# A change to a kernel

A Trainium2 kernel in raw Bass for eight cores. Each change is traced through the code before it is run; then its result is given, and at the end why.

## The inputs

From the reference program:

~~~python
D_MODEL = 1024
BATCH = 16
SEQ = 2048
DEPTH = 4
N_MIXERS = 3
D_FF = 4 * D_MODEL
N_GROUPS = 4
GROUP_DIM = D_MODEL // N_GROUPS
POOL_WINDOWS = (2, 4, 8, 16)
CONV_WIDTH = 31
CONV_PAD = CONV_WIDTH // 2
D_CONV = D_MODEL
NORM_EPS = 1e-6
LN_EPS = 1e-5
RES_SCALE = (2 * DEPTH) ** -0.5
kernel_name = 'hybrid_pool_conv_fourier_encoder'
def setup_inputs(seed: int = 0) -> dict:
    key = jax.random.key(seed)
    keys = iter(jax.random.split(key, 64))
    f32 = jnp.float32
    def dense(shape, fan_in, scale=1.0):
        return jax.random.normal(next(keys), shape, f32) * (scale * fan_in ** -0.5)
    def gain(n):
        return 1.0 + 0.02 * jax.random.normal(next(keys), (n,), f32)
    def bias(n):
        return 0.02 * jax.random.normal(next(keys), (n,), f32)
    inp = {'x': jax.random.normal(next(keys), (BATCH, SEQ, D_MODEL), f32)}
    def mlp_params(i):
        inp[f'l{i}_norm_mlp'] = gain(D_MODEL)
        inp[f'l{i}_mlp_up'] = dense((D_MODEL, D_FF), D_MODEL)
        inp[f'l{i}_mlp_down'] = dense((D_FF, D_MODEL), D_FF, RES_SCALE)
    def pool_params(i):
        inp[f'l{i}_norm_mix'] = gain(D_MODEL)
        inp[f'l{i}_pool_w_in'] = dense((D_MODEL, D_MODEL), D_MODEL)
        inp[f'l{i}_pool_w_group'] = dense((N_GROUPS, GROUP_DIM, GROUP_DIM), GROUP_DIM)
        inp[f'l{i}_pool_scale'] = gain(D_MODEL)
        inp[f'l{i}_pool_w_out'] = dense((D_MODEL, D_MODEL), D_MODEL, RES_SCALE)
        mlp_params(i)
    def conv_params(i):
        inp[f'l{i}_norm_mix'] = gain(D_MODEL)
        inp[f'l{i}_conv_w_in'] = dense((D_MODEL, 2 * D_CONV), D_MODEL)
        inp[f'l{i}_conv_dw'] = dense((CONV_WIDTH, D_CONV), CONV_WIDTH)
        inp[f'l{i}_conv_dw_bias'] = bias(D_CONV)
        inp[f'l{i}_conv_ln_g'] = gain(D_CONV)
        inp[f'l{i}_conv_ln_b'] = bias(D_CONV)
        inp[f'l{i}_conv_w_out'] = dense((D_CONV, D_MODEL), D_CONV, RES_SCALE)
        mlp_params(i)
    def fourier_params(i):
        inp[f'l{i}_norm_mix'] = gain(D_MODEL)
        inp[f'l{i}_fourier_w_in'] = dense((D_MODEL, D_MODEL), D_MODEL)
        inp[f'l{i}_fourier_w_out'] = dense((D_MODEL, D_MODEL), D_MODEL, RES_SCALE)
        mlp_params(i)
    pool_params(0)
    conv_params(1)
    fourier_params(2)
    pool_params(3)
    inp['final_norm'] = gain(D_MODEL)
    return inp
~~~

## The kernel

This version passes the check below. Parts that the changes do not touch are left out, as marked.

~~~python
import math
import numpy as np
import ml_dtypes
import concourse.bass as bass
import concourse.mybir as mybir
from concourse.bass_utils import run_bass_kernel_spmd
F32 = mybir.dt.float32
BF16 = mybir.dt.bfloat16
AF = mybir.ActivationFunctionType
ALU = mybir.AluOpType
POOL_WINDOWS = (2, 4, 8, 16)
CONV_W = 31
CONV_PAD = 15
NORM_EPS = 1e-6
LN_EPS = 1e-5
TT = 512
GRAN = 256
class Cfg:
    def __init__(self, S=2048, D=1024, FF=4096, NSEQ=2, kinds=("pool", "conv", "four", "pool"),
                 layer_ids=None, final=True, SL=512, arena_bytes=220160, dma_scratch=8192):
        self.S, self.D, self.FF, self.NSEQ = S, D, FF, NSEQ
        self.kinds = tuple(kinds)
        self.layer_ids = tuple(layer_ids) if layer_ids is not None else tuple(range(len(kinds)))
        self.final = final
        self.DC = D // 128
        self.GC = self.DC // 4
        self.DG = D // 4
        self.NT = S // TT
        self.TC = S // 128
        self.SL = SL
        self.arena_bytes = arena_bytes
        self.dma_scratch = dma_scratch
        assert D % 512 == 0 and S % TT == 0 and FF % SL == 0 and self.TC % 2 == 0
def vec_layout(cfg):
    lay, off = {}, 0
    def put(name, n):
        nonlocal off
        lay[name] = off
        off += n
    DC = cfg.DC
    for kind, li in zip(cfg.kinds, cfg.layer_ids):
# ... lines 42 to 52 left out
def weight_names(cfg):
    names = []
    for kind, li in zip(cfg.kinds, cfg.layer_ids):
        if kind == "pool":
            names += [(f"l{li}_pool_w_in", (cfg.D, cfg.D)), (f"l{li}_pool_w_gt", (128, 4 * cfg.GC * cfg.DG)),
                      (f"l{li}_pool_w_out", (cfg.D, cfg.D))]
        elif kind == "conv":
            names += [(f"l{li}_conv_w_in", (cfg.D, 2 * cfg.D)), (f"l{li}_conv_w_out", (cfg.D, cfg.D)),
                      (f"l{li}_conv_wsel", (128, cfg.D // 16 * 40))]
        else:
            names += [(f"l{li}_fourier_w_in_t", (cfg.D, cfg.D)), (f"l{li}_fourier_w_out_perm", (cfg.D, cfg.D)),
                      (f"l{li}_fourier_w_out_x", (128, cfg.D))]
        names += [(f"l{li}_mlp_up", (cfg.D, cfg.FF)), (f"l{li}_mlp_down", (cfg.FF, cfg.D))]
    return names
def pack_vecs(cfg, inputs):
    lay, nv = vec_layout(cfg)
    DC = cfg.DC
    V = np.zeros((128, nv), np.float32)
    def colmajor(v):
        return np.asarray(v, np.float32).reshape(DC, 128).T
    for name, off in lay.items():
# ... lines 74 to 89 left out
def const_tables(cfg):
# ... lines 91 to 96 left out
    DG, GC, S, TC, NT = cfg.DG, cfg.GC, cfg.S, cfg.TC, cfg.NT
# ... lines 98 to 111 left out
    def trig(f, tt_, kk):
        return f(2.0 * np.pi * ((np.outer(tt_, kk) % S).astype(np.float64)) / S)
# ... lines 114 to 119 left out
    def chunks(x):
        return x.reshape(x.shape[0] // 128, 128, x.shape[1]).transpose(1, 0, 2).reshape(128, -1)
# ... lines 122 to 124 left out
class Op:
    __slots__ = ("eng", "build", "deps", "signal", "count", "chan", "group", "seq", "waits", "gend")
class Prog:
    ENG = ("pe", "act", "dve", "pool", "sp")
    def __init__(self):
        self.ops = {e: [] for e in self.ENG}
        self.lastw = {}
        self.readers = {}
        self.chan_ops = {}
        self.gcache = {}
        self.seq = 0
# ... lines 136 to 138 left out
        dims = ap.ap
        key = (ap.tensor.name, ap.offset, dims, str(ap.dtype))
# ... lines 141 to 145 left out
        off = ap.offset % pstep if pstep > 0 else ap.offset
# ... lines 147 to 163 left out
    def add(self, eng, build, reads=(), writes=(), chan=None, group=None):
        op = Op()
        op.eng, op.build, op.chan, op.group, op.signal = eng, build, chan, group, False
        op.seq = self.seq
        self.seq += 1
        deps = {}
        def dep(d):
            if d is None:
                return
            if d.chan is None and d.eng == "pe" and eng == "pe" and chan is None:
                return
            if chan is not None and d.chan == chan and d.group == group:
                return
            key = ("c", d.chan) if d.chan else ("e", d.eng)
            cur = deps.get(key)
            if cur is None or d.seq > cur.seq:
                deps[key] = d
        rg = set()
        for ap in reads:
            rg.update(self.gran(ap))
        wg = set()
        for ap in writes:
            wg.update(self.gran(ap))
        for g in rg:
            dep(self.lastw.get(g))
        for g in wg:
            dep(self.lastw.get(g))
            rd = self.readers.get(g)
            if rd:
                for r in rd.values():
                    dep(r)
        mykey = ("c", chan) if chan else ("e", eng)
        for g in rg:
            if g not in wg:
                self.readers.setdefault(g, {})[mykey] = op
        for g in wg:
            self.lastw[g] = op
            self.readers[g] = {}
        op.deps = list(deps.values())
        for d in op.deps:
            d.signal = True
        self.ops[eng].append(op)
        if chan:
            self.chan_ops.setdefault(chan, []).append(op)
        return op
    def finalize(self):
# ... lines 210 to 225 left out
        for e in self.ENG:
            waited = {}
            for op in self.ops[e]:
                w = []
                for d in op.deps:
                    if d.chan:
                        key, val = ("c", d.chan), d.gend
                    else:
                        key, val = ("e", d.eng), d.count
                    if waited.get(key, 0) < val:
                        waited[key] = val
                        w.append((key, val))
                op.waits = w
    def sem_keys(self):
        keys = [("e", e) for e in self.ENG if any(o.chan is None for o in self.ops[e])]
        keys += [("c", ch) for ch in self.chan_ops]
        return keys
    def emit(self, block, sems, final_waits):
        attr = {"pe": "tensor", "act": "scalar", "dve": "vector", "pool": "gpsimd", "sp": "sync"}
        for e in self.ENG:
            ops = self.ops[e]
            if not ops:
                continue
            def body(eng, ops=ops, e=e):
                for op in ops:
                    for key, val in op.waits:
                        eng.wait_ge(sems[key], val)
                    ins = op.build(eng)
                    if op.chan:
                        ins.then_inc(sems[("c", op.chan)], 16)
                    elif op.signal:
                        ins.then_inc(sems[("e", e)], 1)
                if e == "sp":
                    for key, val in final_waits:
                        eng.wait_ge(sems[key], val)
            getattr(block, attr[e])(body)
def al(x, a=GRAN):
    return (x + a - 1) // a * a
class Rot:
    def __init__(self, items):
        self.items = list(items)
        self.i = 0
    def next(self):
        v = self.items[self.i % len(self.items)]
        self.i += 1
        return v
class Builder:
    def __init__(self, cfg):
        self.cfg = cfg
        self.P = Prog()
        self.nc = bass.Bass("TRN2", target_bir_lowering=False, dynamic_dma_scratch_size=cfg.dma_scratch)
        self.out_final = []
    def mm(self, out, lhsT, rhs, start, stop):
        self.P.add("pe", lambda e: e.matmul(out, lhsT, rhs, start=start, stop=stop),
                   reads=[lhsT, rhs], writes=[out])
    def act(self, out, in_, func, bias=None, scale=None, eng="act"):
        reads = [in_]
        kw = {}
        if bias is not None:
            kw["bias"] = bias
            if not isinstance(bias, (int, float)):
                reads.append(bias)
        if scale is not None:
            kw["scale"] = scale
            if not isinstance(scale, (int, float)):
                reads.append(scale)
        self.P.add(eng, lambda e: e.activation(out, in_, func, **kw), reads=reads, writes=[out])
    def tt(self, out, in0, in1, op, eng="dve"):
        self.P.add(eng, lambda e: e.tensor_tensor(out, in0, in1, op), reads=[in0, in1], writes=[out])
    def ts(self, out, in0, s1, op0, s2=None, op1=None, eng="dve"):
        reads = [in0] + [s for s in (s1, s2) if s is not None and not isinstance(s, (int, float))]
        if op1 is None:
            self.P.add(eng, lambda e: e.tensor_scalar(out, in0, s1, None, op0), reads=reads, writes=[out])
        else:
            self.P.add(eng, lambda e: e.tensor_scalar(out, in0, s1, s2, op0, op1), reads=reads, writes=[out])
    def scan(self, out, in0, in1):
        self.P.add("dve", lambda e: e.tensor_tensor_scan(out, in0, in1, 0.0, ALU.add, ALU.subtract),
                   reads=[in0, in1], writes=[out])
    def stt(self, out, in0, scalar, in1, op0, op1, eng="dve"):
        reads = [in0, in1] + ([] if isinstance(scalar, (int, float)) else [scalar])
        self.P.add(eng, lambda e: e.scalar_tensor_tensor(out, in0, scalar, in1, op0, op1),
                   reads=reads, writes=[out])
    def copy(self, out, in_, eng="dve"):
        if eng == "act":
            self.act(out, in_, AF.Copy)
        else:
            self.P.add(eng, lambda e: e.tensor_copy(out, in_), reads=[in_], writes=[out])
    def recip(self, out, in_):
        self.P.add("dve", lambda e: e.reciprocal(out, in_), reads=[in_], writes=[out])
    def memset(self, ap, val, eng="dve"):
        self.P.add(eng, lambda e: e.memset(ap, val), writes=[ap])
    def dma(self, q, chan, group, out, in_, **kw):
        return self.P.add(q, lambda e: e.dma_start(out=out, in_=in_, **kw), reads=[in_], writes=[out],
                          chan=chan, group=group)
    def view(self, off, dtype, dims):
        esz = 2 if dtype == BF16 else 4
        n = 1
        for d in dims:
            n *= d
        nb = n * esz
        assert off % 4 == 0 and nb % 4 == 0, (off, nb)
        assert off + nb <= self.cfg.arena_bytes, ("arena overflow", off, nb, self.cfg.arena_bytes)
        ap = self.arena[:, off // 4:(off + nb) // 4]
        if dtype != F32:
            ap = ap.bitcast(dtype)
        if len(dims) == 2:
            ap = ap.rearrange("p (a b) -> p a b", a=dims[0])
        elif len(dims) == 3:
            ap = ap.rearrange("p (a b c) -> p a b c", a=dims[0], b=dims[1])
        return ap
    def slab_plan(self):
        cfg = self.cfg
        D, DC, FF, SL = cfg.D, cfg.DC, cfg.FF, cfg.SL
        W = self.wdram
        plan = []
        ns = FF // SL
        assert ns == 8 and 2 * DC * 128 * 8 == self.W_SLOT
        def rows(ap):
            return ap.rearrange("(kc p) n -> p kc n", p=128)
        p = 0
        for q in range(cfg.NSEQ):
            for kind, li in zip(cfg.kinds, cfg.layer_ids):
                if kind == "pool":
                    win, wo = W[f"l{li}_pool_w_in"], W[f"l{li}_pool_w_out"]
                    plan.append(((q, li, "in"), p, [(0, (DC, D), rows(win))]))
                    plan.append(((q, li, "out"), 1 - p, [(0, (DC, D), rows(wo))]))
                elif kind == "conv":
                    win, wo = W[f"l{li}_conv_w_in"], W[f"l{li}_conv_w_out"]
                    hw = D // 2
                    for h in range(2):
                        plan.append(((q, li, "in", h), (p, 1 - p)[h],
                                     [(0, (DC, hw), rows(win[:, h * hw:(h + 1) * hw])),
                                      (DC * hw * 2, (DC, hw), rows(win[:, D + h * hw:D + (h + 1) * hw]))]))
                    plan.append(((q, li, "out"), p, [(0, (DC, D), rows(wo))]))
                else:
                    win, wo = W[f"l{li}_fourier_w_in_t"], W[f"l{li}_fourier_w_out_perm"]
                    plan.append(((q, li, "in"), p, [(0, (DC, D), rows(win))]))
                    plan.append(((q, li, "out"), 1 - p, [(0, (DC, D), rows(wo))]))
                if kind != "pool":
                    p = 1 - p
                up, dn = W[f"l{li}_mlp_up"], W[f"l{li}_mlp_down"]
                for s in (0, 1, 2, 3, 6, 4, 7, 5):
                    slot = s - 4 if s >= 6 else (p + s) % 2
                    plan.append(((q, li, s), slot,
                                 [(0, (DC, SL), rows(up[:, s * SL:(s + 1) * SL])),
                                  (DC * SL * 2, (SL // 128, D), rows(dn[s * SL:(s + 1) * SL, :]))]))
        self.w_free = [True] * 4
        self.w_map = {}
        return plan
    def w_issue(self):
        while self.w_issued < len(self.plan) and self.w_free[self.plan[self.w_issued][1]]:
            key, slot, pieces = self.plan[self.w_issued]
            self.w_free[slot] = False
            views = []
            for (off, dims, src) in pieces:
                dst = self.view(self.W_SLOTS[slot] + off, BF16, dims)
                views.append(dst)
                if self.w_issued == 0 and self.cfg.kinds[0] == "pool":
                    q = dims[1] // 4
                    for g in range(3, -1, -1):
                        self.dma("pool", f"wf{g}", key, dst[:, :, g * q:(g + 1) * q], src[:, :, g * q:(g + 1) * q])
                elif self.w_issued == 1:
                    self.P.add("pool", lambda e, dst=dst, src=src: e.dma_start(out=dst, in_=src),
                               reads=[src, self.X[:, :, 2 * TT:3 * TT]], writes=[dst], chan=f"w{slot}", group=key)
                else:
                    self.dma("pool", f"w{slot}", key, dst, src)
            self.w_map[key] = (slot, views)
            self.w_issued += 1
    def w_get(self, *key):
        self.w_issue()
        return self.w_map[(self.seq_i,) + key][1]
    def w_release(self, *key):
        slot, _v = self.w_map[(self.seq_i,) + key]
        self.w_free[slot] = True
        self.w_issue()
    def vcol(self, name, c, n=1):
        o = self.vlay[name] + c
        return self.VEC[:, o:o + n]
    class NormState:
        def __init__(self, gname, final=False, seq=0, late=False):
            self.gname, self.final, self.seq, self.late = gname, final, seq, late
            self.pending = None
            self.deferred = []
            self.done = set()
            self.after = None
            self.loadq = []
    def emit_pre(self, n, j):
        sl = slice(j * TT, (j + 1) * TT)
        for c in range(self.cfg.DC):
            if n.late:
                self.act(self.H[:, c, sl], self.X[:, c, sl], AF.Copy, scale=self.vcol(n.gname, c))
                self.act(self.SQT[:, c, :], self.X[:, c, sl], AF.Square)
            else:
                self.act(self.H[:, c, sl], self.X[:, c, sl], AF.Square)
        n.pending = j
    def flush_stats(self, n):
        cfg = self.cfg
        j = n.pending
        if j is None:
            return
        n.pending = None
        if n.final and n.loadq:
            self._ready(n.after, n.loadq.pop(0), False)
        sl = slice(j * TT, (j + 1) * TT)
        bank = self.rotS.next()
        for c in range(cfg.DC):
            sq = self.SQT[:, c, :] if n.late else self.H[:, c, sl]
            self.mm(bank, self.ONES, sq, c == 0, c == cfg.DC - 1)
        r = self.RT[j] if n.late else self.RS.next()
        self.act(r, bank, AF.Ln, bias=self.vcol("eps", 0), scale=1.0 / cfg.D)
        self.act(r, r, AF.Exp, scale=-0.5)
        if n.late:
            n.done.add(j)
            return
        def scale(c):
            dst = self.O[j][:, c, :] if n.final else self.H[:, c, sl]
            self.stt(dst, self.X[:, c, sl], self.vcol(n.gname, c), r, ALU.mult, ALU.mult)
            if c < cfg.DC - 1:
                return
            if n.final:
                self.out_final.append(self.dma("sp", f"out{j // 3}", ("o", n.seq, j),
                                               self.outT[n.seq][:, sl].rearrange("(c p) t -> p c t", p=128),
                                               self.O[j]))
                if n.after is not None:
                    self.load_x_tile(n.seq + 1, j)
                    n.loadq.append(j)
            n.done.add(j)
        self.dveq += [(scale, c) for c in range(cfg.DC)]
    def dve_pop(self, k=None):
        while self.dveq and k != 0:
            f, c = self.dveq.pop(0)
            f(c)
            k = None if k is None else k - 1
    def flush_post(self, n):
        self.flush_stats(n)
        self.dve_pop()
    def flush_now(self):
        self.flush_post(self.cur)
    def load_x_tile(self, s, j):
        sl = slice(j * TT, (j + 1) * TT)
        self.dma("sp", f"xin{j}", ("x", s, j), self.X[:, :, sl],
                 self.xT[s][:, sl].rearrange("(c p) t -> p c t", p=128))
    def _ready(self, n, j, drain=True):
        if n is None:
            return
        if self.h_free:
            self.flush_stats(n)
            if drain:
                self.dve_pop()
            self.emit_pre(n, j)
        else:
            n.deferred.append(j)
    def x_ready(self, j):
        self._ready(self.nxt, j)
    def drain(self, n):
        if n is None:
            return
        assert self.h_free
        while n.deferred:
            self.flush_post(n)
            self.emit_pre(n, n.deferred.pop(0))
    def need_H(self, j):
        n = self.cur
        while j not in n.done:
            assert self.h_free
            if self.dveq:
                self.dve_pop()
            elif n.pending is not None:
                self.flush_post(n)
            elif n.deferred:
                self.emit_pre(n, n.deferred.pop(0))
            else:
                raise AssertionError(("H tile never produced", j))
    def rms_stats_sq(self, j):
        raise NotImplementedError
    def proj_residual(self, wout, src_of_kc, j, nk):
        cfg = self.cfg
        sl = slice(j * TT, (j + 1) * TT)
        for oc in range(cfg.DC):
            bank = self.rotA.next()
            for kc in range(nk):
                self.mm(bank, wout[:, kc, oc * 128:(oc + 1) * 128], src_of_kc(kc), kc == 0, kc == nk - 1)
            self.tt(self.X[:, oc, sl], self.X[:, oc, sl], bank, ALU.add)
        self.x_ready(j)
    def mlp(self, li, order):
        cfg = self.cfg
        DC, SL, NT = cfg.DC, cfg.SL, cfg.NT
        FCS = SL // 128
        nslab = cfg.FF // SL
        assert nslab >= 2
        flex = self.FLEX
        A = [self.view(flex + i * FCS * TT * 2, BF16, (FCS, TT)) for i in range(2)]
# ... lines 518 to 520 left out
        last = nslab - 2
# ... lines 522 to 537 left out
        def down(i):
            s, j = steps[i]
            wd = self.w_get(li, s)[1]
            sl = slice(j * TT, (j + 1) * TT)
            a = A[i % 2]
            for dc in range(DC):
                bank = self.rotD.next()
                for fc in range(FCS):
                    self.mm(bank, wd[:, fc, dc * 128:(dc + 1) * 128], a[:, fc, :], fc == 0, fc == FCS - 1)
                self.tt(self.X[:, dc, sl], self.X[:, dc, sl], bank, ALU.add)
                self.dve_pop(1)
                if s == last and dc == 3 and self.nxt is not None:
                    self.flush_stats(self.nxt)
            if s == nslab - 1:
                self.x_ready(j)
            if (s, j) == steps[i] and (i + 1 == len(steps) or all(t[0] != s for t in steps[i + 1:])):
                self.w_release(li, s)
        up(0)
        for i in range(len(steps)):
# ... lines 557 to 559 left out
    def pool_layer(self, li):
        cfg = self.cfg
        DC, GC, DG, S, NT = cfg.DC, cfg.GC, cfg.DG, cfg.S, cfg.NT
        PL = 16
        L = PL + S + 8
        off = self.FLEX
        NU = 4
        Ub = []
        for _i in range(NU):
            Ub.append(self.view(off, F32, (L,))); off += L * 4
        assert off >= self.RT_OFF + NT * TT * 4 + DC * TT * 2
        Pm = self.view(off, BF16, (DC, S)); off += DC * S * 2
        off = self.FLEX_END - L * 4 - DC * DG * 2
        T = self.view(off, F32, (L,))
        WGT = self.view(off, F32, (DC, DG)); off += L * 4
        WGS = self.view(off, BF16, (DC, DG)); off += DC * DG * 2
        assert off <= self.FLEX_END and self.FLEX + DC * S * 2 + NU * L * 4 <= self.FLEX_END - L * 4 - DC * DG * 2
        (win,) = self.w_get(li, "in")
        (wout,) = self.w_get(li, "out")
        self.dma("sp", "wgt", (li, self.seq_i), WGT, self.wdram[f"l{li}_pool_w_gt"])
        for kc in range(DC):
            self.act(WGS[:, kc, :], WGT[:, kc, :], AF.Copy, scale=self.vcol(f"l{li}_pool_scale", kc))
        eo = self.vlay["edges"]
        chunks = [g * GC + oc for g in range(3, -1, -1) for oc in range(GC)]
        for u in Ub:
            self.memset(u[:, 0:PL], 0.0)
            self.memset(u[:, PL + S:L], 0.0)
        def stageA(i, tiles):
            ci = chunks[i]
            u = Ub[i % NU]
            for j in tiles:
                self.need_H(j)
                bank = self.rotA.next()
                for kc in range(DC):
                    self.mm(bank, win[:, kc, ci * 128:(ci + 1) * 128], self.H[:, kc, j * TT:(j + 1) * TT],
                            kc == 0, kc == DC - 1)
                self.act(u[:, PL + j * TT:PL + (j + 1) * TT], bank, AF.Copy)
        def stageB(i):
            ci = chunks[i]
            g = ci // GC
            w = POOL_WINDOWS[g]
            half = w // 2
            u = Ub[i % NU]
            if w >= 8:
                n = S + half - 1
                self.scan(T[:, 0:n], u[:, PL:PL + n], u[:, PL - 2 * half:PL - 2 * half + n])
                tw = T[:, half - 1:half - 1 + S]
            else:
                b0 = PL - half
                n = S + w - 2
                self.tt(T[:, 0:n], u[:, b0:b0 + n], u[:, b0 + 1:b0 + 1 + n], ALU.add)
                if w == 4:
                    self.tt(T[:, 0:S], T[:, 0:S], T[:, 2:2 + S], ALU.add)
                tw = T[:, 0:S]
            ee = tw.rearrange("p (a b) -> p a b", b=half)[:, 0:S // half:S // half - 1, :]
            el = self.VEC[:, eo + g * 16:eo + g * 16 + w].rearrange("p (a b) -> p a b", a=2)
            self.tt(ee, ee, el, ALU.mult)
            self.stt(Pm[:, ci, :], tw, 1.0 / w, u[:, PL:PL + S], ALU.mult, ALU.subtract)
        def compose(g):
            bs = []
            for mc in range(GC):
                for nh in range(2):
                    bank = self.rotA.next()
                    for kd in range(GC):
                        self.mm(bank, WGS[:, g * GC + kd, mc * 128:(mc + 1) * 128],
                                wout[:, g * GC + kd, nh * 512:(nh + 1) * 512], kd == 0, kd == GC - 1)
                    bs.append((mc, nh, bank))
            for mc, nh, bank in bs:
                self.act(wout[:, g * GC + mc, nh * 512:(nh + 1) * 512], bank, AF.Copy)
        first = self.seq_i == 0 and li == cfg.layer_ids[0]
        for j in range(NT - 1):
            if j == NT - 2 and not first:
                self.flush_now()
            for i in range(NU):
                stageA(i, [j])
        for g in range(4):
            compose(g)
        for i in range(DC):
            stageA(i, [NT - 1] if i < NU else range(NT))
            stageB(i)
        self.w_release(li, "in")
        ebanks = [self.rotA.next() for _ in range(6)]
        for n, ci in enumerate(chunks):
            for oc in range(6):
                self.mm(ebanks[oc], wout[:, ci, oc * 128:(oc + 1) * 128], Pm[:, ci, 0:TT], n == 0, n == DC - 1)
        for j in range(NT):
            sl = slice(j * TT, (j + 1) * TT)
            for oc in range(DC):
                if j == 0 and oc < 6:
# ... lines 649 to 656 left out
    def conv_layer(self, li):
        cfg = self.cfg
        DC, S, NT, D = cfg.DC, cfg.S, cfg.NT, cfg.D
        P8, NQ = 8, 5
        NG, TAU = D // 16, S // P8
        VW = TAU + 4
# ... lines 663 to 666 left out
        VP = self.view(vp0, BF16, (NG, VW))
        CP = self.view(base, F32, (NG, TAU))
        r2 = al(vp0 + NG * VW * 2)
        off = r2
        VS = []
        for _i in range(2):
            VS.append(self.view(off, BF16, (P8, TAU))); off += S * 2
        SG = Rot([self.view(off + i * TT * 4, F32, (TT,)) for i in range(2)]); off += 2 * TT * 4
        WSEL = self.view(off, BF16, (NG * NQ, P8)); off += NG * NQ * P8 * 2
        TW = []
        for _i in range(3):
            TW.append(self.view(off, BF16, (2 * NQ, 16, P8))); off += 2 * NQ * 128 * 2
        SQP = []
# ... lines 680 to 682 left out
        off = r2
        ST = self.view(off, BF16, (DC, P8, TAU)); off += DC * S * 2
# ... lines 685 to 687 left out
        MEAN = self.view(off, F32, (TAU,)); off += TAU * 4
        RSTD = self.view(off, F32, (TAU,)); off += TAU * 4
        MSQ = self.RS.next()[:, 0:TAU]
# ... lines 691 to 713 left out
        def spread(c):
            for g in range(8):
                self.dma("sp", f"vp{c % 2}", (li, self.seq_i, c), VP[:, c * 8 + g, 2:2 + TAU],
                         VS[c % 2][16 * g:16 * g + 16, :, :])
# ... lines 718 to 730 left out
        (wout,) = self.w_get(li, "out")
        def build(i):
            self.tt(TW[i % 3], self.MASK.rearrange("p (a b) -> p a b", a=16).unsqueeze(1)
                    .broadcast_to([128, 2 * NQ, 16, P8]),
                    WSEL[:, i * 2 * NQ:(i + 1) * 2 * NQ, :].unsqueeze(2).broadcast_to([128, 2 * NQ, 16, P8]),
                    ALU.mult)
        sbank = self.rotS.next()
        def stats(i):
            sq = SQP[i % 3]
            for h in range(2):
                self.mm(sbank, self.RONE, sq[:, h, :, :], i == 0 and h == 0, i == NG // 2 - 1 and h == 1)
        build(0)
        build(1)
        for i in range(NG // 2):
            bank = self.rotA.next()
            T = TW[i % 3]
# ... lines 747 to 765 left out
        self.act(RSTD, RSTD, AF.Exp, scale=-0.5)
# ... lines 767 to 799 left out
    def four_layer(self, li):
        cfg = self.cfg
        DC, GC, DG, S, NT, D = cfg.DC, cfg.GC, cfg.DG, cfg.S, cfg.NT, cfg.D
        assert GC == 2 and DG == 256 and S == 2048 and D == 1024
        NCOL = DG + 2
        off = self.FLEX
        WAB = self.view(off, BF16, (DC, 4, NCOL))
        QT = self.view(off, BF16, (4, 1026)); off = al(off + DC * 4 * NCOL * 2)
        AB = self.view(off, BF16, (17, 512)); off += 17 * 512 * 2
        A9 = self.view(off, BF16, (9, 128)); off = al(off + 9 * 128 * 2)
        PT = self.view(off, BF16, (5, 1026))
        HEb = [self.view(off + i * 2052, BF16, (1026,)) for i in range(2)]
        HOb = [self.view(off + 4104 + i * 2052, BF16, (1026,)) for i in range(2)]
        off = al(off + 5 * 1026 * 2)
        TB = self.view(off, BF16, (5 * 514 + 12 * 512,))
        CE = TB[:, 0:5 * 514].rearrange("p (a b) -> p a b", a=5)
        CO, SE, SO = [TB[:, 5 * 514 + i * 2048:5 * 514 + (i + 1) * 2048].rearrange("p (a b) -> p a b", a=4)
                      for i in range(3)]
        off = al(off + (5 * 514 + 12 * 512) * 2)
        W9 = self.view(off, BF16, (D,)); off += D * 2
        HX = self.view(off, BF16, (DC, 128)); off += DC * 128 * 2
# ... lines 821 to 824 left out
        (wout,) = self.w_get(li, "out")
        WS = wt
# ... lines 827 to 829 left out
        n = 0
        def evac(out, in_, scale=None):
            nonlocal n
            if n % 2 == 0:
                if scale is None:
                    self.copy(out, in_, eng="act")
                else:
                    self.act(out, in_, AF.Copy, scale=scale)
            elif scale is None:
                self.copy(out, in_, eng="dve")
            else:
                self.ts(out, in_, scale, ALU.mult)
            n += 1
        def compose(dc):
            for g in range(4):
                bank = self.rotS.next()
                for kc in range(GC):
                    self.mm(bank[:, 0:NCOL], wt[:, g * GC + kc, dc * 128:(dc + 1) * 128], self.CSC[:, kc, :],
                            kc == 0, kc == GC - 1)
                self.copy(WAB[:, dc, g, :], bank[:, 0:NCOL], eng="act")
# ... lines 850 to 864 left out
        def folds(kc):
            h = Hf[kc]
            he, ho, hc = HEb[kc % 2], HOb[kc % 2], Hc[kc]
            self.tt(he[:, 1:1024], h[:, 1:1024], h[:, 2047:1024:-1], ALU.add)
            self.tt(ho[:, 1:1024], h[:, 1:1024], h[:, 2047:1024:-1], ALU.subtract)
            self.tt(hc[:, 0, 1:512], he[:, 1:512], he[:, 1023:512:-1], ALU.add)
            self.tt(hc[:, 1, 1:512], he[:, 1:512], he[:, 1023:512:-1], ALU.subtract)
            self.tt(hc[:, 2, 1:512], ho[:, 1:512], ho[:, 1023:512:-1], ALU.subtract)
            self.tt(hc[:, 3, 1:512], ho[:, 1:512], ho[:, 1023:512:-1], ALU.add)
        def lhs(u, kc):
            if u == 16:
                return HX[:, kc, :]
            return Hc[kc][:, u // 4, (u % 4) * 128:(u % 4 + 1) * 128]
        def rhs(u, kc):
            o = 0 if (u < 8 or u == 16) else 128
            return WAB[:, kc, :, o:o + 128]
        first = [0, 4, 8, 12, 1, 5]
        banks = [self.rotA.next() for _ in first]
        for kc in range(DC):
# ... lines 884 to 904 left out
        scale = 1.0 / math.sqrt(S)
        UE, UO, VE, VO = (0, 1, 2, 3, 16), (4, 5, 6, 7), (8, 9, 10, 11), (12, 13, 14, 15)
        def ce_l(g, i):
            return AB[:, UE[i], g * 128:(g + 1) * 128] if g < 4 else A9[:, i, :]
        def co_l(g, i):
            return AB[:, UO[i], g * 128:(g + 1) * 128] if g < 4 else A9[:, 5 + i, :]
# ... lines 911 to 938 left out
        def we(g, oc):
            return WS[:, g, oc * 128:(oc + 1) * 128] if g < 4 else W9[:, oc * 128:(oc + 1) * 128]
# ... lines 941 to 968 left out
        self.w_release(li, "in")
        self.h_free = True
        self.drain(self.nxt)
    def finish(self, s):
        cfg = self.cfg
        if not cfg.final:
            self.out_final.append(self.dma("sp", "out0", ("o", s), self.outT[s].rearrange("(c p) t -> p c t", p=128),
                                           self.X))
            return
        for j in range(cfg.NT):
            self.need_H(j)
        n = self.cur
        while n.loadq:
            self._ready(n.after, n.loadq.pop(0))
    def build(self):
        cfg = self.cfg
        nc = self.nc
        DC, S, D = cfg.DC, cfg.S, cfg.D
        lay, nv = vec_layout(cfg)
        self.vlay = lay
        xT = nc.dram_tensor("xT", [cfg.NSEQ, D, S], F32, kind="ExternalInput").ap()
        vecs = nc.dram_tensor("vecs", [128, nv], F32, kind="ExternalInput").ap()
        cmat = nc.dram_tensor("cmat", [128, 384], BF16, kind="ExternalInput").ap()
        has_four = "four" in cfg.kinds
        if has_four:
            dftc = nc.dram_tensor("dftc", [128, cfg.GC, cfg.DG + 2], BF16, kind="ExternalInput").ap()
            self.dtab = nc.dram_tensor("dtab", [128, 5 * 514 + 12 * 512], BF16, kind="ExternalInput").ap()
        self.wdram = {}
        for name, shape in weight_names(cfg):
            self.wdram[name] = nc.dram_tensor(name, list(shape), F32, kind="ExternalInput").ap()
        self.outT = nc.dram_tensor("outT", [cfg.NSEQ, D, S], F32, kind="ExternalOutput").ap()
        off = 0
        self.X_OFF = off; off += DC * S * 4
        self.H_OFF = off; off += DC * S * 2
        nvb = (nv * 4 + 3) // 4 * 4
        small = nvb + 384 * 2 + (cfg.GC * (cfg.DG + 2) * 2 if has_four else 0) + 2 * TT * 4
        self.W_SLOT = max(DC * cfg.SL * 2 + (cfg.SL // 128) * D * 2, DC * D * 2)
        self.W_SLOT = (self.W_SLOT + 255) // 256 * 256
# ... lines 1007 to 1012 left out
        with nc.allow_low_precision("bf16 matmul operands, fp32 accumulation"), \
                nc.sbuf_tensor("arena", [128, cfg.arena_bytes // 4], F32) as arena, \
                nc.psum_tensor("ps", [128, 8, TT], F32) as ps:
            self.arena = arena
            def flexview(off_, dtype, dims):
                return real_view(off_, dtype, dims)
            so = self.SM_OFF
            self.VEC = self.view(so, F32, (nv,)); so += nvb
            CM = self.view(so, BF16, (384,)); so += 768
# ... lines 1022 to 1039 left out
            if has_four:
                self.dma("sp", "c0", "c", self.CSC, dftc)
            self.h_free = True
            self.RT_OFF = self.FLEX + 14336
            self.RT = [self.view(self.RT_OFF + i * TT * 4, F32, (TT,)) for i in range(cfg.NT)]
            self.SQT = self.view(self.RT_OFF + cfg.NT * TT * 4, BF16, (DC, TT))
            ooff = self.RT_OFF + cfg.NT * TT * 4 + DC * TT * 2
            self.W_SLOTS = [self.W_OFF, self.W_OFF + self.W_SLOT, ooff, ooff + self.W_SLOT]
            ooff += 2 * self.W_SLOT
            self.O = [self.view(o, F32, (DC, TT)) for o in (ooff, ooff, ooff, self.W_SLOTS[2])]
            assert ooff + DC * TT * 4 <= self.FLEX_END, (ooff, self.FLEX, self.FLEX_END, nv, self.SM_OFF)
            self.plan = self.slab_plan()
            self.w_issued = 0
            self.xT = xT
            NS = Builder.NormState
            norms = []
            for s in range(cfg.NSEQ):
                row = []
                for kind, li in zip(cfg.kinds, cfg.layer_ids):
                    row.append(NS(f"l{li}_norm_mix", seq=s))
                    row.append(NS(f"l{li}_norm_mlp", seq=s, late=True))
                if cfg.final:
                    row.append(NS("final_norm", final=True, seq=s))
                else:
                    row.append(None)
                norms.append(row)
            if cfg.final:
                for s in range(cfg.NSEQ - 1):
                    norms[s][-1].after = norms[s + 1][0]
            self.cur = self.nxt = None
            for s in range(cfg.NSEQ):
                self.seq_i = s
                row = norms[s]
                if s == 0 or not cfg.final:
                    for j in range(cfg.NT):
                        self.load_x_tile(s, j)
                        self._ready(row[0], j)
                k = 0
                for kind, li in zip(cfg.kinds, cfg.layer_ids):
# ... lines 1079 to 1092 left out
            P = self.P
# ... lines 1094 to 1100 left out
            with contextlib.ExitStack() as es:
                sems = {}
                for k in keys:
                    sems[k] = es.enter_context(nc.semaphore(f"s_{k[0]}_{k[1]}"))
# ... lines 1105 to 1107 left out
_KINDS = ("pool", "conv", "four", "pool")
def make_in_maps(cfg, inputs, x_shards):
# ... lines 1110 to 1121 left out
    for kind, li in zip(cfg.kinds, cfg.layer_ids):
# ... lines 1123 to 1140 left out
        DG = cfg.DG
# ... lines 1142 to 1151 left out
    for xs in x_shards:
# ... lines 1153 to 1156 left out
def kernel(**inputs):
    x = np.asarray(inputs["x"], np.float32)
    B, S, D = x.shape
    ncores = 8
    nseq = B // ncores
    cfg = Cfg(S=S, D=D, FF=4 * D, NSEQ=nseq, kinds=_KINDS, final=True)
    xT = np.ascontiguousarray(x.transpose(0, 2, 1))
# ... lines 1164 to 1167 left out
    outT = np.concatenate([np.asarray(r["outT"]) for r in res.results], axis=0)
    return np.ascontiguousarray(outT.transpose(0, 2, 1)).astype(np.float32)
~~~

## The check

Each version is built for the chip and then run in the instruction-level simulator with its race detector on. The run must end, and the outputs must be finite and agree with the reference within bounds. A version can fail by a data race, a semaphore race, a deadlock, NaN or inf, wrong values, a read of memory that it has not written, or a refusal by the build. The simulator fills memory that was never written with NaN and refuses most reads of bytes that still belong to an earlier tile. The race detector takes semaphore waits and drains, with what follows from them, as order. Queue order serves between TensorE's matmuls and transposes, except in the row-tile case below; on another engine it does not order a compute instruction's write after an earlier compute instruction's read, whatever the distance. It also counts as data races, when nothing orders them, two engines on one PSUM bank and 32-partition quadrant, reads included; two matmuls from different row tiles of one tiling mode into one bank and quadrant; and two Pool instructions in which different Q7 cores both read or both write the same 16 partitions, the cores being counted from each operand's start partition. A wait on an engine's compute instruction covers its earlier compute instructions. Most reads of SBUF or PSUM bytes last written under another tensor's name are refused, padding included.

## Change 1, to the kernel above

~~~diff
--- before.py
+++ after.py
@@ -335,7 +335,7 @@
         return ap
     def slab_plan(self):
         cfg = self.cfg
-        D, DC, FF, SL = cfg.D, cfg.DC, cfg.FF, cfg.SL
+        D, DC, FF, SL, S = cfg.D, cfg.DC, cfg.FF, cfg.SL, cfg.S
         W = self.wdram
         plan = []
         ns = FF // SL
@@ -348,6 +348,8 @@
                 if kind == "pool":
                     win, wo = W[f"l{li}_pool_w_in"], W[f"l{li}_pool_w_out"]
                     plan.append(((q, li, "in"), p, [(0, (DC, D), rows(win))]))
+                    if q > 0 and li == cfg.layer_ids[0] and cfg.final:
+                        plan.append(((q, li, "x"), 1 - p, [(0, (DC, TT), rows(self.xT[q][:, S - TT:S]))]))
                     plan.append(((q, li, "out"), 1 - p, [(0, (DC, D), rows(wo))]))
                 elif kind == "conv":
                     win, wo = W[f"l{li}_conv_w_in"], W[f"l{li}_conv_w_out"]
@@ -378,7 +380,7 @@
             self.w_free[slot] = False
             views = []
             for (off, dims, src) in pieces:
-                dst = self.view(self.W_SLOTS[slot] + off, BF16, dims)
+                dst = self.view(self.W_SLOTS[slot] + off, F32 if key[2] == "x" else BF16, dims)
                 views.append(dst)
                 if self.w_issued == 0 and self.cfg.kinds[0] == "pool":
                     q = dims[1] // 4
@@ -404,11 +406,13 @@
     class NormState:
         def __init__(self, gname, final=False, seq=0, late=False):
             self.gname, self.final, self.seq, self.late = gname, final, seq, late
-            self.pending = None
+            self.pending = []
+            self.xsrc = {}
+            self.rsrc = None
             self.deferred = []
             self.done = set()
             self.after = None
-            self.loadq = []
+            self.dst = {}
     def emit_pre(self, n, j):
         sl = slice(j * TT, (j + 1) * TT)
         for c in range(self.cfg.DC):
@@ -416,41 +420,78 @@
                 self.act(self.H[:, c, sl], self.X[:, c, sl], AF.Copy, scale=self.vcol(n.gname, c))
                 self.act(self.SQT[:, c, :], self.X[:, c, sl], AF.Square)
             else:
-                self.act(self.H[:, c, sl], self.X[:, c, sl], AF.Square)
-        n.pending = j
+                x = n.xsrc[j][:, c, :] if j in n.xsrc else self.X[:, c, sl]
+                self.act(n.scr[:, c, :] if n.final and j == 3 else self.H[:, c, sl], x, AF.Square)
+        n.pending.append(j)
     def flush_stats(self, n):
         cfg = self.cfg
-        j = n.pending
-        if j is None:
+        if not n.pending:
             return
-        n.pending = None
-        if n.final and n.loadq:
-            self._ready(n.after, n.loadq.pop(0), False)
+        j = n.pending.pop(0)
         sl = slice(j * TT, (j + 1) * TT)
         bank = self.rotS.next()
         for c in range(cfg.DC):
-            sq = self.SQT[:, c, :] if n.late else self.H[:, c, sl]
+            if n.late:
+                sq = self.SQT[:, c, :]
+            else:
+                sq = n.scr[:, c, :] if n.final and j == 3 else self.H[:, c, sl]
             self.mm(bank, self.ONES, sq, c == 0, c == cfg.DC - 1)
-        r = self.RT[j] if n.late else self.RS.next()
+        r = self.RT[j] if n.late or (n.rsrc and j < 2) else self.RS.next()
         self.act(r, bank, AF.Ln, bias=self.vcol("eps", 0), scale=1.0 / cfg.D)
         self.act(r, r, AF.Exp, scale=-0.5)
         if n.late:
             n.done.add(j)
             return
+        if n.final:
+            tail = n.after is None and j == cfg.NT - 1
+            o = n.dst[j]
+            if j < cfg.NT - 1:
+                shape = [128, cfg.DC, TT]
+                self.tt(o, self.X[:, :, sl], r.unsqueeze(1).broadcast_to(shape), ALU.mult, eng="pool")
+                self.tt(o, o, self.vcol(n.gname, 0, cfg.DC).unsqueeze(2).broadcast_to(shape), ALU.mult, eng="pool")
+            for c in range(cfg.DC):
+                if j == cfg.NT - 1:
+                    self.stt(o[:, c, :], self.X[:, c, sl], self.vcol(n.gname, c), r, ALU.mult, ALU.mult)
+                if tail and c % 2 == 1 or not tail and c == cfg.DC - 1:
+                    c0 = c - 1 if tail else 0
+                    self.out_final.append(self.dma(
+                        "sp", f"out{j}", ("o", n.seq, j),
+                        self.outT[n.seq][c0 * 128:(c + 1) * 128, sl].rearrange("(c p) t -> p c t", p=128),
+                        o[:, c0:c + 1, :]))
+            if n.after is not None:
+                self.load_x_tile(n.seq + 1, j)
+            n.done.add(j)
+            return
         def scale(c):
-            dst = self.O[j][:, c, :] if n.final else self.H[:, c, sl]
-            self.stt(dst, self.X[:, c, sl], self.vcol(n.gname, c), r, ALU.mult, ALU.mult)
-            if c < cfg.DC - 1:
-                return
-            if n.final:
-                self.out_final.append(self.dma("sp", f"out{j // 3}", ("o", n.seq, j),
-                                               self.outT[n.seq][:, sl].rearrange("(c p) t -> p c t", p=128),
-                                               self.O[j]))
-                if n.after is not None:
-                    self.load_x_tile(n.seq + 1, j)
-                    n.loadq.append(j)
-            n.done.add(j)
+            x = n.xsrc[j][:, c, :] if j in n.xsrc else self.X[:, c, sl]
+            self.stt(self.H[:, c, sl], x, self.vcol(n.gname, c), r, ALU.mult, ALU.mult)
+            if c == cfg.DC - 1:
+                n.done.add(j)
         self.dveq += [(scale, c) for c in range(cfg.DC)]
+    def fin_hook(self, six, j, dc):
+        n = self.nxt
+        a = n.after
+        if six and (dc == 3 and j in (1, 2) or dc == 7 and j == 3):
+            self.flush_stats(n)
+            if a is not None and j == 2:
+                a.xsrc[2] = n.dst[0]
+                self.dma("sp", "xs", ("xs", n.seq), n.dst[0],
+                         self.xT[n.seq + 1][:, 2 * TT:3 * TT].rearrange("(c p) t -> p c t", p=128))
+        if a is not None:
+            if dc == 7 and six and j >= 2:
+                self.emit_pre(a, j - 2)
+            if dc == 3 and not six and j >= 2:
+                self.flush_stats(a)
+                if j == 3:
+                    self.emit_pre(a, 2)
+        if dc == 7 and not six:
+            if j == 3:
+                self.dve_pop()
+            if j == 3 and a is not None:
+                a.xsrc[3] = self.w_map[(n.seq + 1, self.cfg.layer_ids[0], "x")][1][0]
+                self.emit_pre(a, 3)
+                n.dst[3] = a.xsrc[3]
+            self.emit_pre(n, j)
     def dve_pop(self, k=None):
         while self.dveq and k != 0:
             f, c = self.dveq.pop(0)
@@ -490,7 +531,7 @@
             assert self.h_free
             if self.dveq:
                 self.dve_pop()
-            elif n.pending is not None:
+            elif n.pending:
                 self.flush_post(n)
             elif n.deferred:
                 self.emit_pre(n, n.deferred.pop(0))
@@ -546,9 +587,12 @@
                     self.mm(bank, wd[:, fc, dc * 128:(dc + 1) * 128], a[:, fc, :], fc == 0, fc == FCS - 1)
                 self.tt(self.X[:, dc, sl], self.X[:, dc, sl], bank, ALU.add)
                 self.dve_pop(1)
-                if s == last and dc == 3 and self.nxt is not None:
+                if self.nxt is not None and self.nxt.final:
+                    if s >= last:
+                        self.fin_hook(s == last, j, dc)
+                elif s == last and dc == 3 and self.nxt is not None:
                     self.flush_stats(self.nxt)
-            if s == nslab - 1:
+            if s == nslab - 1 and not (self.nxt is not None and self.nxt.final):
                 self.x_ready(j)
             if (s, j) == steps[i] and (i + 1 == len(steps) or all(t[0] != s for t in steps[i + 1:])):
                 self.w_release(li, s)
@@ -575,10 +619,8 @@
         WGS = self.view(off, BF16, (DC, DG)); off += DC * DG * 2
         assert off <= self.FLEX_END and self.FLEX + DC * S * 2 + NU * L * 4 <= self.FLEX_END - L * 4 - DC * DG * 2
         (win,) = self.w_get(li, "in")
-        (wout,) = self.w_get(li, "out")
-        self.dma("sp", "wgt", (li, self.seq_i), WGT, self.wdram[f"l{li}_pool_w_gt"])
-        for kc in range(DC):
-            self.act(WGS[:, kc, :], WGT[:, kc, :], AF.Copy, scale=self.vcol(f"l{li}_pool_scale", kc))
+        if self.fin is None:
+            self.dma("sp", "wgt", (li, self.seq_i), WGT, self.wdram[f"l{li}_pool_w_gt"])
         eo = self.vlay["edges"]
         chunks = [g * GC + oc for g in range(3, -1, -1) for oc in range(GC)]
         for u in Ub:
@@ -627,16 +669,44 @@
             for mc, nh, bank in bs:
                 self.act(wout[:, g * GC + mc, nh * 512:(nh + 1) * 512], bank, AF.Copy)
         first = self.seq_i == 0 and li == cfg.layer_ids[0]
-        for j in range(NT - 1):
-            if j == NT - 2 and not first:
-                self.flush_now()
-            for i in range(NU):
-                stageA(i, [j])
-        for g in range(4):
+        begun = {}
+        if self.fin is not None:
+            for j in range(NT - 1):
+                for i in range(NU):
+                    stageA(i, [j])
+                if j < 2:
+                    self.flush_stats(self.cur)
+                    self.dve_pop()
+                if j == 0:
+                    self.dma("sp", "wgt", (li, self.seq_i), WGT, self.wdram[f"l{li}_pool_w_gt"])
+                if j == 1:
+                    self.flush_stats(self.fin)
+                    self.fin = None
+                    self.w_release(li, "x")
+            begun = {i: NT - 1 for i in range(NU)}
+        elif first:
+            for j in range(NT - 1):
+                for i in range(NU):
+                    stageA(i, [j])
+            begun = {i: NT - 1 for i in range(NU)}
+        else:
+            stageA(0, range(NT - 1))
+            stageA(1, range(NT - 1))
+            self.flush_now()
+            stageA(2, range(NT - 1))
+            begun = {i: NT - 1 for i in range(3)}
+        for i in range(DC):
+            stageA(i, range(begun.get(i, 0), NT))
+            if i == 0:
+                for kc in range(DC):
+                    self.act(WGS[:, kc, :], WGT[:, kc, :], AF.Copy, scale=self.vcol(f"l{li}_pool_scale", kc))
+            stageB(i)
+            if i == 5:
+                (wout,) = self.w_get(li, "out")
+            if i == 6:
+                compose(3)
+        for g in (2, 1, 0):
             compose(g)
-        for i in range(DC):
-            stageA(i, [NT - 1] if i < NU else range(NT))
-            stageB(i)
         self.w_release(li, "in")
         ebanks = [self.rotA.next() for _ in range(6)]
         for n, ci in enumerate(chunks):
@@ -975,11 +1045,10 @@
             self.out_final.append(self.dma("sp", "out0", ("o", s), self.outT[s].rearrange("(c p) t -> p c t", p=128),
                                            self.X))
             return
-        for j in range(cfg.NT):
-            self.need_H(j)
-        n = self.cur
-        while n.loadq:
-            self._ready(n.after, n.loadq.pop(0))
+        if self.cur.after is None:
+            self.flush_stats(self.cur)
+        else:
+            self.fin = self.cur
     def build(self):
         cfg = self.cfg
         nc = self.nc
@@ -993,6 +1062,7 @@
         if has_four:
             dftc = nc.dram_tensor("dftc", [128, cfg.GC, cfg.DG + 2], BF16, kind="ExternalInput").ap()
             self.dtab = nc.dram_tensor("dtab", [128, 5 * 514 + 12 * 512], BF16, kind="ExternalInput").ap()
+        self.xT = xT
         self.wdram = {}
         for name, shape in weight_names(cfg):
             self.wdram[name] = nc.dram_tensor(name, list(shape), F32, kind="ExternalInput").ap()
@@ -1046,11 +1116,10 @@
             ooff = self.RT_OFF + cfg.NT * TT * 4 + DC * TT * 2
             self.W_SLOTS = [self.W_OFF, self.W_OFF + self.W_SLOT, ooff, ooff + self.W_SLOT]
             ooff += 2 * self.W_SLOT
-            self.O = [self.view(o, F32, (DC, TT)) for o in (ooff, ooff, ooff, self.W_SLOTS[2])]
+            self.O = [self.view(o, F32, (DC, TT)) for o in (ooff, ooff, self.W_SLOTS[2], self.W_SLOTS[3])]
             assert ooff + DC * TT * 4 <= self.FLEX_END, (ooff, self.FLEX, self.FLEX_END, nv, self.SM_OFF)
             self.plan = self.slab_plan()
             self.w_issued = 0
-            self.xT = xT
             NS = Builder.NormState
             norms = []
             for s in range(cfg.NSEQ):
@@ -1066,6 +1135,12 @@
             if cfg.final:
                 for s in range(cfg.NSEQ - 1):
                     norms[s][-1].after = norms[s + 1][0]
+                    norms[s + 1][0].rsrc = True
+                for s in range(cfg.NSEQ):
+                    norms[s][-1].dst = dict(zip(range(4), self.O))
+                    norms[s][-1].scr = self.view(self.W_SLOTS[3] if s < cfg.NSEQ - 1 else self.W_SLOTS[2], BF16,
+                                                 (DC, TT))
+            self.fin = None
             self.cur = self.nxt = None
             for s in range(cfg.NSEQ):
                 self.seq_i = s
~~~

### Trace

1. The hunks in order.
   - `slab_plan`: adds an `"x"` entry, slot `1 - p`, which loads the last 512 columns of `xT[1]`.
   - `w_issue`: views that entry as F32.
   - `NormState`: `pending` becomes a list; adds `xsrc`, `rsrc`, `dst`.
   - `emit_pre`/`flush_stats`: squares may go to `scr`; r may be `RT[0..1]`; final tiles 0 to 2 are scaled on Pool, tile 3 on DVE; channels `out0..out3`.
   - `fin_hook`: new, called in `down`, using channel `xs`.
   - `need_H`: truth test on a list.
   - `mlp`: the final norm skips `x_ready`.
   - `pool_layer`: WGT, WGS, `wout` and `compose` move; tile order changes.
   - `finish`, `build`: set `fin`, `O`, `scr`, `rsrc`; `self.xT` is set earlier.

2. Slots. For q=0, p goes 0, 0, 1, 0, 0, so q=1 starts with p=0: in uses slot 0, x slot 1, out slot 1. Layer 3's slabs 0,1,2,3,6,4,7,5 use slots 0,1,0,1,2,0,3,1. `in` can issue when slab 4 is released, `x` when slab 5 is. Is the `x` view present when `fin_hook` looks it up at (7,3)? Lines 518 to 537 of `mlp` are partly left out, so the step order is not printed. `last = nslab - 2 = 6` with the hook's tests implies (6,0),(7,0),...,(6,3),(7,3) at the end, after slab 5. The key is then in `w_map`. Size: 8*512*4 = 16384 bytes, exactly `W_SLOT` (2*8*128*8 = 16384). `self.xT` is now assigned before `slab_plan`. Each key has an index 2.

3. Can `out` overwrite slot 1 while x is needed? `w_free[1]` stays False until `self.w_release(li, "x")`, and the plan issues in order, so nothing later, slots 2 and 3 included, is loaded before that release.

4. `pending` on seq 0, by hand. (7,0) dc7: emit final 0. (6,1) dc3: flush final 0, load X tile 0 of seq 1. (7,1): emit 1. (6,2) dc3: flush 1, load X tile 1, and `xs` loads new tile 2 into `dst[0]`; dc7: emit a0. (7,2) dc3: flush a0; dc7: emit final 2. (6,3) dc7: flush final 2, load X tile 2, emit a1. (7,3) dc3: flush a1, emit a2; dc7: pop all scales, emit a3 from slot 1, set `dst[3]`, emit final 3. This leaves a.pending = [2, 3] and final pending = [3]. No pop meets the wrong tile.

5. Do those squares destroy live H? Final j<3 squares overwrite H tile j at (7,j), after `up` of slab 7 on that tile. a0 writes H tile 0 after its final statistics at (6,1); a1 writes tile 1 after (6,2); a2 writes tile 2 after (6,3). a3 writes tile 3, while final 3 uses `scr`, so the two do not collide. `RT[0]` is rewritten at (7,2) and `RT[1]` at (7,3), after the slab-7 `up` of tiles 0 and 1. The use of RT itself is in left-out lines.

6. Buffers. O[0] and O[1] are one region: O[1]'s Pool write needs out0's read finished. `readers` holds that DMA, so the Pool op waits. `xs` likewise waits on out1. Nothing else writes `dst[0]` while xsrc[2] lives: final 2 uses W_SLOTS[2], final 3 slot 1. O[2] overwrites slab 6 at (6,3) dc7, after its last `down` matmul in program order. `scr` is W_SLOTS[3] in seq 0, written at (7,3) dc7 after slab 7's last matmul. In seq 1 `scr` is W_SLOTS[2], which shares bytes with O[2]; the square waits on out2's read, a stall only.

7. The pool layer on seq 1. Does an early write hit xsrc[2] or scr? With offsets from FLEX: RT ends at 22528, SQT at 30720, W_SLOTS[2] at 30720, W_SLOTS[3] at 47104, O[0] at 63488 to 79872. Ub takes 4*2072*4 = 33152 bytes, so it reaches only W_SLOTS[2], already being written out, and the memsets wait. Pm covers 33152 to 65920, first written in `stageB`. WGT and T sit at FLEX_END-12384 and may touch O[0]; hence the `wgt` DMA follows `flush_stats(self.cur)` and `self.dve_pop()` at j=0, which together consume a2.

8. Trips of the fin loop. j=0: `need_H(0)` is done because (7,3) popped everything; then a2 is flushed. j=1: H tile 1; a3 is flushed and popped, reading slot 1; then final 3 writes slot 1, out3 starts and X tile 3 is loaded; then x is released and `out` is issued. The order a3-read, final-write is the needed one. j=2: H tile 2 is done. `stageA(0, [3])` finds H tile 3.

9. The other branches. First layer: three tiles done by `_ready`, with 3 pending, which `need_H` flushes. Layer 3: `stageA(0, range(3))` needs tiles 0 to 2, done after `x_ready(3)`; `flush_now` then finishes 3. `begun` covers chunks 0 to 2 and chunk 3 runs all four. Ub[0] is reused by chunk 4 after `stageB(0)`. T aliases WGT; WGS reads WGT at i=0 before `stageB(0)` writes T. `wout` is fetched at i=5, before `compose(3)` at i=6; groups 2, 1, 0 follow. All four compositions precede the output matmuls.

10. Race and semaphore questions. Pool's second multiply is in place on `o`. `dep` skips only PE-to-PE and one DMA group, so Pool waits on Pool. The Trainium skill's GPSIMD page requires such a wait only where another core wrote the partitions; here every operand starts at partition 0. Operands are SBUF, so Pool is legal. Could two groups mix on `w1`? `out` waits for final 3's DVE write and out3; that write itself waited on x's full count. The tail's four out3 DMAs share one group that only the end waits for. `out0` to `out3` of seq 1 come after seq 0's waiters through later X and matmul dependencies. `finalize`, `gran` and the final-wait lines are partly left out.

11. Deadlock: every dependency points to an earlier op in `seq`, and each engine emits in that order. A straddled group could break this, but no op between the tail's DMAs reads or overwrites their data, so no cycle forms.

12. PSUM: each statistics group takes a fresh `rotS` bank and finishes before the next begins. `compose(3)` takes four `rotA` banks between chunks, emptied by ACT under tracked dependencies. A 512-column fp32 output is one bank, as the skill's PSUM page requires.

13. Weighing. The riskiest new access is final tile 3 written into slot 1, where xsrc[3] lay; `self.dve_pop()` before `self.flush_stats(self.fin)` closes it, along with the tracker. Next is `wgt` over xsrc[2], closed by its place after the j=0 flush and pop. No fault was found in printed lines; the doubt is in the unseen step order and `gran` with an innermost step of 0. The forecast is a pass.

Verdict before the run: it passes the check (chance of passing: 85 in 100).

### Result

The version passed the check.

## Why change 1 passed

A near version was refused by the build:

~~~text
ValueError: I-44601: Engine Pool is invalid for TensorScalarPtr instruction. Must be DVE. A scalar_tensor_tensor runs only on the Vector engine (DVE), and the compiler refuses the program. Use nc.vector.scalar_tensor_tensor
  line 1167, in build: P.emit(block, sems, list(finals.items()))
  line 261, in emit: getattr(block, attr[e])(body)
  line 253, in body: ins = op.build(eng)
  line 306, in <lambda>: self.P.add(eng, lambda e: e.scalar_tensor_tensor(out, in0, scalar, in1, op0, op1),
~~~

From that version to this one (the hunks that bear on the fault; 7 others are left out):

~~~diff
--- before.py
+++ after.py
@@ -443,7 +446,11 @@
             tail = n.after is None and j == cfg.NT - 1
             o = n.dst[j]
+            if j < cfg.NT - 1:
+                shape = [128, cfg.DC, TT]
+                self.tt(o, self.X[:, :, sl], r.unsqueeze(1).broadcast_to(shape), ALU.mult, eng="pool")
+                self.tt(o, o, self.vcol(n.gname, 0, cfg.DC).unsqueeze(2).broadcast_to(shape), ALU.mult, eng="pool")
             for c in range(cfg.DC):
-                self.stt(o[:, c, :], self.X[:, c, sl], self.vcol(n.gname, c), r, ALU.mult, ALU.mult,
-                         eng="dve" if tail else "pool")
+                if j == cfg.NT - 1:
+                    self.stt(o[:, c, :], self.X[:, c, sl], self.vcol(n.gname, c), r, ALU.mult, ALU.mult)
                 if tail and c % 2 == 1 or not tail and c == cfg.DC - 1:
                     c0 = c - 1 if tail else 0
~~~

The likeliest place to break is the new Pool work for final tiles 0 to 2, and the rule comes from the message: a `scalar_tensor_tensor` runs only on DVE.

The near version issued `self.stt(..., eng="dve" if tail else "pool")` in the final-norm loop, so every tile except the tail put `scalar_tensor_tensor` on Pool. The build stopped in `emit` with I-44601, "Engine Pool is invalid for TensorScalarPtr instruction". The lambda in the message is the one in `stt`.

Here tiles with `j < cfg.NT - 1` use two `self.tt(..., eng="pool")` multiplies, first by the broadcast `r`, then by the broadcast gain columns. The one remaining `self.stt` in that loop runs for `j == cfg.NT - 1` on the default `eng="dve"`. The GPSIMD page describes `TENSOR_TENSOR` on Pool, all operands are in SBUF, and the second multiply waits on the first because `dep` skips only PE-to-PE and one DMA group.

The new buffer reuse also holds: `self.dve_pop()` consumes xsrc[3] before `self.flush_stats(self.fin)` overwrites slot 1, and the `wgt` load follows the j=0 flush and pop. The near version's other differences never reached the simulator; their effect is not run.

On a chip. No chip run of this version is shown, and a pass in the simulator leaves that open.

The trace in hindsight. The forecast was right; steps 4, 6 and 8 carry it, and their orders recount correctly.

Step 10's "Operands are SBUF, so Pool is legal" is false as a reason: the near version's operands were in SBUF too and were refused, because the instruction decides.

Step 7's "it reaches only W_SLOTS[2]" holds only for Ub's far end: Ub spans 0 to 33152 from FLEX, covering RT (14336 to 22528) and SQT as well. That is harmless, since `dve_pop` has consumed RT[0] and RT[1] by the end of (7,3) and `j < 2` sends tiles 2 and 3 to RS.

Steps 2, 5, 10 and 12 rest partly on left-out lines (step order, `up`, `finalize`, `gran`, `rotS`). The pass settles the step order and the zero-step broadcast for the checker.

To carry over. When elementwise work moves to Pool, check that the instruction itself is allowed there, not just that its operands are in SBUF: `scalar_tensor_tensor` is refused, while two broadcast `tensor_tensor` multiplies build.
